# A change to a kernel

A Trainium2 kernel in Tile. Each change is traced through the code before it is run; then its result is given, and at the end why.

## The inputs

From the reference program:

~~~python
D_MODEL = 1024
BATCH = 1
SEQ = 2048
DEPTH = 1
D_INNER = D_MODEL
HEAD_DIM = 64
N_HEADS = D_INNER // HEAD_DIM
N_MIXERS = 2
GRID_W = 64
NA_ROWS = 8
NA_COLS = 16
NA_QBLOCK = 16
NA_KBLOCK = NA_QBLOCK + NA_COLS
DIL_PAIRS = ((128, 1), (512, 4), (2048, 16))
N_DIL_GROUPS = len(DIL_PAIRS)
RMS_EPS = 1e-6
NEG_INF = -1e30
kernel_name = "hybrid_natten_dilated_encoder"
_drawn_inputs = setup_inputs
def setup_inputs(seed: int = 0) -> dict:
    key = jax.random.key(seed)
    ks = jax.random.split(key, 10)
    f32 = jnp.float32
    n_in_a = 4 * D_INNER
    n_in_b = (3 * N_DIL_GROUPS + 1) * D_INNER
    return {
        "x": jax.random.normal(ks[0], (BATCH, SEQ, D_MODEL), f32),
        "norm_0": 1.0 + 0.02 * jax.random.normal(ks[1], (D_MODEL,), f32),
        "w_in_0": jax.random.normal(ks[2], (D_MODEL, n_in_a), f32) * D_MODEL ** -0.5,
        "rpb_0": 0.02 * jax.random.normal(ks[3], (N_HEADS, 2 * NA_ROWS - 1, 2 * NA_COLS - 1), f32),
        "w_out_0": jax.random.normal(ks[4], (D_INNER, D_MODEL), f32) * D_INNER ** -0.5,
        "norm_1": 1.0 + 0.02 * jax.random.normal(ks[5], (D_MODEL,), f32),
        "w_in_1": jax.random.normal(ks[6], (D_MODEL, n_in_b), f32) * D_MODEL ** -0.5,
        "w_out_1": jax.random.normal(ks[7], (D_INNER, D_MODEL), f32) * D_INNER ** -0.5,
        "norm_f": 1.0 + 0.02 * jax.random.normal(ks[8], (D_MODEL,), f32),
    }
def setup_inputs(seed=0):
    import zlib
    import numpy as np
    out = dict(_drawn_inputs(seed))
    spreads = {}
    factors = {'norm_0': 8.0, 'rpb_0': 24.106, 'norm_f': 8.985}
    for name, (base, spread) in spreads.items():
        noise = np.random.default_rng([zlib.crc32(name.encode()), seed]).standard_normal(out[name].shape)
        drawn = base * np.exp(spread * noise) if base else spread * noise
        out[name] = __import__('jax').numpy.asarray(drawn.astype(out[name].dtype))
    for name, factor in factors.items():
        out[name] = (out[name] * factor).astype(out[name].dtype)
    return out
~~~

## The kernel

This version passes the check below. Parts that the changes do not touch are left out, as marked.

~~~python
from contextlib import ExitStack
import numpy as np
import concourse.bass as bass
import concourse.tile as tile
from concourse import mybir
from concourse._compat import with_exitstack
from concourse.masks import make_identity
F32 = mybir.dt.float32
F32R = mybir.dt.float32r
BF16 = mybir.dt.bfloat16
I32 = mybir.dt.int32
AF = mybir.ActivationFunctionType
# ... lines 13 to 15 left out
S, D, H, HD = 2048, 1024, 16, 64
# ... lines 17 to 27 left out
PLAIN = 6
# ... lines 29 to 35 left out
MASK_ALL = sum(sum(n) for n in MASK_N[:2])
LAST_ALL = sum(MASK_N[2])
KINDS = {"q": 0, "k": 4, "v": 8, "g": 12}
def mask_table():
    out = []
    for t, (u0, u1) in enumerate(TYPE_ROWS):
        T = (0, 1, 3)[t]
        for c, (v0, v1) in enumerate(TYPE_COLS):
            C = (0, 1, 3)[c]
# ... lines 45 to 59 left out
def build(ctx, tc, x, xr, xt, wg, rpb, last, w_out, n0, nf, masks, out):
# ... lines 61 to 76 left out
    qp = pool("qp", 2)
    vp = pool("vp", 2)
    vhalf = []
    def vh(shape, dt, nm):
# ... lines 81 to 84 left out
    sp = pool("sp", 2)
    xp = pool("xp", 8)
    mkp = pool("mkp", 1)
    pt = pool("pt", 1)
    mp = pool("mp", 10)
    ep = pool("ep", 2)
# ... lines 91 to 93 left out
    lp = pool("lp", 1)
# ... lines 95 to 103 left out
    for _ in range(8):
# ... lines 105 to 115 left out
    def rsqrt(y, m, n):
# ... lines 117 to 120 left out
        for _ in range(3):
# ... lines 122 to 132 left out
    def load_item(it):
# ... lines 134 to 138 left out
        elif kind == "w":
# ... lines 140 to 142 left out
    def use_item(it):
# ... lines 144 to 149 left out
        elif kind == "w":
# ... lines 151 to 252 left out
    def consume(n, asked=False, turn=False):
        for _ in range(n):
# ... lines 255 to 284 left out
    def must(*keys):
        assert all(k in written for k in keys), keys
        for n in range(len(later) - 1, -1, -1):
            if later[n][1] in keys:
                for _ in range(n + 1):
# ... lines 290 to 295 left out
    def give(kind, hp, c, t, bank_=False):
# ... lines 297 to 300 left out
        to, at = (lambda o: lay(kind, o), of(kind, t)) if bank_ else (lambda o: o, t)
        if kind == "g":
            sg = ev([128, 512], F32, "sg")
            nc.scalar.activation(to(sg), at, AF.Tanh, scale=0.5)
            nc.vector.scalar_tensor_tensor(to(sg), to(sg), 1.0, at, op0=OP.add, op1=OP.mult)
            store(("g", hp, c), 12, lambda: nc.sync.dma_start(sgd[hp][:, s], sg))
            return
        if bank_:
            t = ev([128, 512], F32, kind)
            nc.scalar.activation(to(t), at, AF.Copy, scale=HD ** -0.5 if kind == "q" else 1.0)
        elif kind == "q":
# ... lines 312 to 337 left out
    order7 = (1, 6, 2, 7, 5, 4, 3)
    uses = {1: ("A11", "B11"), 2: ("A12", "B21"), 3: ("S4", "B22"), 4: ("A22", "T4"),
            5: ("S1", "T1"), 6: ("S2", "T2"), 7: ("S3", "T3")}
    quarter = {"A11": 0, "A12": 1, "A21": 2, "A22": 3}
    def seven_products(us, c0, X1, also):
        seq = [(n, P) for n in range(len(us)) for P in order7]
        last = len(us) - 1
        A, F, B, U = {}, {}, {}, {}
        made = [0]
        def load_w(n, f):
            A[n, f] = raw([128, 512], F32, "raw")
            k, j = us[n]
            b = 512 * quarter[f]
            nc.sync.dma_start(A[n, f], wg[KINDS[k] + j, :, b:b + 512])
        def form(n, P):
            src = A[n, uses[P][0]]
# ... lines 354 to 356 left out
        def sum_(n, f):
            a, b, o = {"S1": ("A21", "A22", OP.add), "S2": ("S1", "A11", OP.subtract),
                       "S3": ("A11", "A21", OP.subtract), "S4": ("A12", "S2", OP.subtract)}[f]
            A[n, f] = xp([128, 512], F32, "s") if f in ("S1", "S2") else A[n, {"S3": "A21", "S4": "A12"}[f]]
            nc.vector.tensor_tensor(A[n, f], A[n, a], A[n, b], o)
# ... lines 362 to 374 left out
        def keep(n):
            kind = us[n][0]
            U[n, 1] = ep([128, 512], F32, "p1")
            nc.scalar.activation(lay(kind, U[n, 1]), of(kind, B[n, 1]), AF.Copy)
        def add(n, i, P):
            kind = us[n][0]
            U[n, i] = xp([128, 512], F32, "u")
            nc.vector.tensor_tensor(lay(kind, U[n, i]), of(kind, B[n, P]), lay(kind, U[n, 1]), OP.add)
# ... lines 383 to 389 left out
        def ahead(i, lead=6):
            n, j = divmod(i, 7)
            if j == 5 and n + 2 <= last:
                for f in ("A21", "A22", "A11"):
                    load_w(n + 2, f)
            if j == 0 and n + 1 <= last:
                load_w(n + 1, "A12")
            while made[0] < len(seq) and made[0] <= i + lead:
                form(*seq[made[0]])
                made[0] += 1
            f = {0: "S1", 1: "S2", 2: "S3", 4: "S4"}.get(j)
            if f and n + 1 <= last:
                sum_(n + 1, f)
        def run():
            then = []
            for i, (n, P) in enumerate(seq):
# ... lines 406 to 410 left out
                elif P == 6:
                    add(n, "2", 6)
                elif P == 2:
# ... lines 414 to 417 left out
                elif P == 7:
                    add(n, "3", 7)
                elif P == 5:
                    out_(n, 1, c0 + 1, 5, U[n, "3"], then)
                elif P == 4:
                    out_(n, 1, c0, 4, U[n, 1], then)
                elif P == 3:
                    out_(n, 0, c0 + 1, 3, U[n, "2"], then)
# ... lines 426 to 454 left out
    def split_v(u, a, b, ks=(0, 1), by=None, fresh=True):
        t = VR[u, a, b].rearrange("p (k c) -> p k c", c=256)
        if ks[0] == 0 and (a == 0 if by is None else a == 1) and fresh:
# ... lines 458 to 486 left out
    def stage_one():
        us = [("k", j) for j in range(4)] + [(k, j) for j in range(4) for k in "qg"]
        X1 = {f: [(xs([128, 512], F32R, "h"), xs([128, 512], F32R, "l")) for _ in range(4)]
              for f in ("B12", "B11", "B21", "B22")}
        spot = mkp([128, 3, 512], F32, "spot")
        land = {f: [p([128, n], F32, "land")[:, :512] for _ in range(4)]
                for f, p, n in (("x22", xp, 512), ("x11", vh, 512))}
        land["x12"] = [kp([128, 960], F32, "land")[:, :512] for _ in range(2)] + [xp([128, 512], F32, "land") for _ in range(2)]
        sixth = sixths()
        land["x21"] = [spot[:, k] for k in range(3)] + [lp([128, 512], F32, "land")]
        slots = [(mp, 512)] * 8 + [(sp, 512)] * 2 + sixth[:2] + [(vh, 512)] * 4
        slots += sixth[2:] + [(mp, 512)] * 2 + [(qp, 512)] * 2
        def load(f, k):
            load_x(0, f, k, land[f][k])
        def split(f, t, k, scale=None):
            if f == "T1":
                X1.setdefault(f, []).append((xs([128, 512], F32R, "h"), xs([128, 512], F32R, "l")))
            elif f[0] == "T":
# ... lines 505 to 507 left out
        def load_rows(*hs):
            for t, j in hs:
                rows_in[t, j] = mp([128, 512], F32, "row")
# ... lines 511 to 514 left out
        def also(n, i):
# ... lines 516 to 519 left out
            if m < 8 and i == 2:
                more_rows[m] = xp([128, 512], F32, "row"), xp([128, 512], F32, "row")
# ... lines 522 to 532 left out
            if (n, i) == (-3, 5):
                spot2 = mkp([128, 3, 512], F32, "spot")
                L2["x11"] = [spot2[:, k] for k in range(3)] + [lp([128, 512], F32, "land")]
                for k in range(4):
                    load_x(2, "x11", k, L2["x11"][k])
            if (n, i) == (-2, 2):
                L2["x21"] = [xp([128, 512], F32, "land") for _ in range(4)]
# ... lines 540 to 546 left out
            if n == 0:
                if i == 0:
                    for a, b in ((0, 0), (1, 0), (0, 1)):
                        load_v0(0, a, b)
                    X2["B11"] = [(xs([128, 512], F32R, "h"), xs([128, 512], F32R, "l")) for _ in range(4)]
                    for k in (0, 1):
                        split_to(*X2["B11"][k], L2["x11"][k], None)
                elif i == 1:
                    for a, b in ((1, 1), (0, 2), (1, 2)):
                        load_v0(0, a, b)
                    for k in (2, 3):
                        split_to(*X2["B11"][k], L2["x11"][k], None)
                    split_v(0, 0, 0)
                    split_v(0, 1, 0)
                elif i == 2:
                    X2["B21"] = [(xs([128, 512], F32R, "h"), xs([128, 512], F32R, "l")) for _ in range(4)]
                    split_v(0, 0, 1)
                elif i == 3:
                    split_v(0, 1, 1)
                    L2["x12"] = [vh([128, 512], F32, "land") for _ in range(4)]
# ... lines 567 to 570 left out
                elif i in (4, 5):
                    for k in (0, 1) if i == 4 else (2, 3):
                        split_to(*X2["B21"][k], L2["x21"][k], None)
# ... lines 574 to 581 left out
        load_x(0, "x11", 0, land["x11"][0], parts_[0])
        nc.scalar.activation(onesr, ones, AF.Copy)
        load_v0(0, 1, 0, cols=parts_[0])
        load_x(0, "x11", 0, land["x11"][0], parts_[1])
# ... lines 586 to 588 left out
        for b in (1, 2, 3):
            for j in range(2):
                for a in range(2):
                    if b == 1:
                        load_v0(0, a, b, cols=parts_[j])
                    elif j == 0:
# ... lines 595 to 602 left out
        for k in range(NK):
            if k == 0:
                for h in range(2):
                    if h == 0:
                        split_v(0, 1, 0, (0,), nc.vector)
                    split_to(*(t[:, parts_[h]] for t in X1["B11"][0]), land["x11"][0][:, parts_[h]], gain("x11", 0))
                    if h == 0:
                        split_v(0, 0, 0, (0,), fresh=False)
                    values_of(X1, 0, (2 * h, 2 * h + 1), (0,))
                continue
            elif k == 1:
                split_v(0, 0, 0, (1,))
                split_v(0, 1, 0, (1,))
            elif k in (2, 3):
                split_v(0, 0, 1, (k - 2,))
                split_v(0, 1, 1, (k - 2,))
            elif k % 2 == 0:
# ... lines 620 to 622 left out
            split("B" + f[1:], land[f][k % 4], k % 4, f)
            values_of(X1, 0, (0, 1, 2, 3), (k,))
        for k in range(4):
            split("B12", land["x12"][k], k, "x12")
# ... lines 627 to 631 left out
        for k in range(4):
            split("B22", land["x22"][k], k, "x22")
# ... lines 634 to 655 left out
        for k in range(4):
            y = ev([128, 512], F32, "y")
            a, b, c = land["x11"][k], land["x12"][k], land["x22"][k]
# ... lines 659 to 668 left out
        def t4():
            for k in range(4):
                d = land["x21"][k]
                nc.vector.scalar_tensor_tensor(d, d, gain("x21", k), land["x11"][k], op0=OP.mult, op1=OP.subtract)
        def some(f, x, *ks):
            return lambda: [split(f, land[x][k], k) for k in ks]
        def slot(*is_):
            return lambda: [ahead(i, -1) for i in is_]
        def t1(*ks):
            return lambda: [split("T1", land["x12"][k], k, "x11") for k in ks]
        v = lambda t: lambda: evac_v(1, t, ps[t])
        tile_v(4, some("T2", "x11", 0, 1, 2, 3))
        tile_v(5, v(4), t4, slot(-9), some("T3", "x22", 0, 1))
        tile_v(6, v(5), some("T3", "x22", 2, 3), slot(-8, -7))
# ... lines 683 to 698 left out
    def stage_two():
        x12, x11, x21 = L2["x12"], L2["x11"], L2["x21"]
        x22 = [xp([128, 512], F32, "land") for _ in range(4)]
        sixth = sixths()
        for k in range(4):
            load_x(2, "x22", k, x22[k])
        slots = {"T2": [(mp, 512)] * 8,
                 "T3": [(sp, 512)] * 2 + sixth[:5] + [(lp, 512)],
                 "T4": [(vh, 512)] * 4 + [(mp, 512)] * 2 + [sixth[5], (qp, 512)]}
        def also(n, i):
            if n == 0:
                if i == 0:
                    load_ahead()
                    load_e(0, 0, xp)[0]()
                elif i == 1:
                    load_e(0, 0, xp)[1]()
                    load_masks()
                elif i == 2:
                    for f in load_e(order[1][0], 0, homes=accs):
# ... lines 718 to 735 left out
        def block(f, x, *ks):
            def g():
                if f not in X2:
                    X2[f] = [(xs([128, 512], F32R, "h"), xs([128, 512], F32R, "l")) for _ in range(4)]
# ... lines 740 to 769 left out
        def t1(*ks):
            def g():
                for k in ks:
                    split_to(*X2["B12"][k], x12[k], None)
                X2["T1"] = X2["B12"]
            return g
        pair(0, (8, 9), both(w(0, 3), lambda: spread_rstd(3)), both(lw(1, 0), block("B12", x12, 0, 1)), block("B12", x12, 2, 3),
             block("B22", x22, 0, 1))
        pair(0, (10, 11), both(v(0, 8, 9), block("B22", x22, 2, 3)), t123(0), t123(1), lw(1, 1))
# ... lines 779 to 782 left out
        pair(1, (14,), both(v(1, 13), form("T3", x22, 0)), form("T3", x22, 1))
        pair(1, (15,), both(v(1, 14), lambda: ahead(-9, -1)), form("T3", x22, 2), form("T3", x22, 3))
# ... lines 785 to 789 left out
        for k in range(4):
            hh[k, 2], hl[k, 2] = X2["B11"][k]
            hh[k, 3], hl[k, 3] = X2["B12"][k]
            hh[4 + k, 2], hl[4 + k, 2] = X2["B21"][k]
            hh[4 + k, 3], hl[4 + k, 3] = X2["B22"][k]
# ... lines 795 to 814 left out
    KT, VT, QT, EM, SG, E = {}, {}, {}, {}, {}, {}
# ... lines 816 to 833 left out
    def load_q(p, T):
        must(("q", p, T))
        def queries():
            QT[p, T] = qp([128, 512], F32, "q")
# ... lines 838 to 845 left out
    def load_sg(p, T):
        must(("g", p, T))
        SG[p, T] = sp([128, 512], F32, "sgt")
        nc.sync.dma_start(SG[p, T], sgd[p][:, T * 512:T * 512 + 512])
    def load_e(p, ty, pool_=None, homes=None):
        r0, r1 = (4, 15) if ty == 0 else (0, 15)
        def rows(s):
            t = (homes[s] if homes else (pool_ or ep)([128, 512], F32, "e"))[:, :480]
            E[p, s] = t.rearrange("p (u v) -> p u v", v=32)
            nc.sync.dma_start(t[:, r0 * 32:r1 * 32], rpb[2 * p + s][:, r0 * 32:r1 * 32])
        return [lambda: rows(0), lambda: rows(1)]
    def bias(p, ty, cty):
# ... lines 858 to 861 left out
        for s in range(2):
            t = mp([128, 512], F32, "em")[:, :n]
            EM[p, ty, cty, s] = t
            (nc.gpsimd if attending[0] or not s else nc.vector).tensor_tensor(
                sh(t), E[p, s][:, u0 + 4:u1 + 4, v0 + 8:v1 + 8].rearrange("p u (s v) -> p s u v", v=8), sh(MK[0][:, m0:m0 + n]), OP.add)
    def load_last(p):
        if p % 2:
            ts = [mp([128, 512], F32, "em") for _ in range(6)]
        else:
            m = mkp([128, 1536], F32, "em")
            e = [ep([128, 512], F32, "em") for _ in range(2)]
            ts = [m[:, :288], m[:, 288:576], m[:, 576:960], m[:, 960:1344], e[0], e[1]]
        fs = []
        at = 0
        for cty, n in enumerate(MASK_N[2]):
            for s in range(2):
                EM[p, 2, cty, s] = t = ts.pop(0)[:, :n]
                fs.append(lambda t=t, a=at, n=n, s=s: nc.sync.dma_start(t, last[2 * p + s, :, a:a + n]))
            at += n
        return fs
    X, PT, O, ST = {}, {}, {}, {}
    def scores(i, between=None):
# ... lines 884 to 896 left out
        for j, (C, pst) in enumerate(got):
            n = (r1 - r0) * width(C)
            X[i, C] = [xp([128, 512], F32, f"x{s}")[:, :n] for s in range(2)]
# ... lines 900 to 923 left out
    def places(m):
        p, T = order[m]
        put, at = {}, [1024, 1024]
        for C in range(4):
# ... lines 928 to 932 left out
            for blk in part:
                for s in range(2):
                    h = blk[2] // 64
                    put[C, blk[0], s, h] = at[h]
                    at[h] += 64
        return put
    def turns(m):
# ... lines 940 to 949 left out
        for b in range(2):
# ... lines 951 to 965 left out
            for n in range(max(len(l) for l in lists)):
                for h in range(2):
                    if n < len(lists[h]):
                        o, C, s, at = lists[h][n]
                        q = slice(64 * h, 64 * h + 64)
                        nc.tensor.transpose(banks_[o // 512, h][:k, o % 512:o % 512 + 64], X[2 * m + b, C][s][q, at:at + k], ident[q, q])
# ... lines 972 to 974 left out
    def values(i):
# ... lines 976 to 983 left out
        for C in cs:
            X.pop((i, C))
            full, part = split(C)
            for b, (strip, _, q0, nq) in enumerate(full + part):
                for s in range(2):
                    h = slice(q0 // 64, (q0 + nq) // 64)
                    at = put[C, strip, s, h.start]
                    to = o[s * 64:s * 64 + 64, C * 128 + q0:C * 128 + q0 + nq]
                    nc.tensor.matmul(to.rearrange("d (h q) -> d h q", q=64) if nq > 64 else to,
                                     vt[:k, strip, s * 64:s * 64 + 64], t[:k, h, at:at + 64] if nq > 64 else t[:k, h.start, at:at + 64],
                                     start=b == 0, stop=b == len(full + part) - 1, skip_group_check=True)
        if cs[1] == 3:
            del VT[p, T]
            og = ev([128, 512], F32, "og")
            nc.vector.tensor_tensor(og, o, SG.pop((p, T)), OP.mult)
            def keep():
                nc.sync.dma_start(ogd[T][:, :, slot(T, p)], og.rearrange("p (i q) -> p i q", i=4))
                written.add(("og", p, T))
                stored_at[p, T] = clock[0]
            store(("og", p, T), 4, keep)
    late = {}
    def late_loads():
        for j in range(2):
            nc.sync.dma_start(accs[j], bass.AP(tensor=nf.tensor, offset=nf.offset + 512 * j,
                                               ap=[[0, 128], [1, 512]]))
            store(("nf", j), 36, lambda j=j: nc.scalar.activation(accs[j], accs[j], AF.Copy, scale=float(D) ** 0.5 * NF_SCALE))
        late["nf"] = accs
    RES, G, Y = {}, {}, {}
    tiles = S // 128
    def og_ready(n):
        T = n // 4
        return all(("og", p, T) in written and clock[0] - stored_at[p, T] >= 12 for p in range(NP))
    def load_og(n):
        T, i = divmod(n, 4)
        must(*[("og", p, T) for p in range(NP)])
        G[n] = t = wp([128, NK, 128], F32, "ograw")
        nc.sync.dma_start(t, ogd[T][:, i])
    def load_res(n, j):
        RES[n, j] = rbp([128, 512], F32, "xr")
        nc.sync.dma_start(RES[n, j], x[n * 128:n * 128 + 128, 512 * j:512 * j + 512])
    def split_og(n):
        t = G[n]
        state["event"] = clock[0]
        h, l = wp([128, NK, 128], F32R, "gh"), wp([128, NK, 128], F32R, "gl")
        for j in range(2):
            s = slice(4 * j, 4 * j + 4)
            nc.scalar.activation(h[:, s], t[:, s], AF.Copy)
            nc.vector.tensor_tensor(l[:, s], t[:, s], h[:, s].bitcast(F32), OP.subtract)
        G[n] = [(h[:, i], l[:, i]) for i in range(NK)]
    squared = [0]
    def add_rows(n, j, ps):
        xr = RES.pop((n, j))
        state["event"] = clock[0]
        if n not in Y:
            Y[n] = [None, None], tiny.tile([128, 8], F32, name="st3")
        y, st = (raw if j and n < 3 else ev)([128, 512], F32, "y"), Y[n][1]
        Y[n][0][j] = y
        if n == tiles - 1:
            cut = [slice(0, 256), slice(256, 512)] if j else [slice(0, 512)]
            for s in cut:
                nc.vector.tensor_tensor(y[:, s], ps[:, s], xr[:, s], OP.add)
            for k, s in enumerate(cut):
                to = st[:, (j if k == 0 else 5):(j if k == 0 else 5) + 1]
                nc.scalar.activation(xr[:, s], y[:, s], AF.Square, scale=0.5 ** 0.5, accum_out=to)
            if j == 0:
                nc.vector.tensor_scalar(st[:, 6:7], st[:, 0:1], 0.5 * D * EPS, None, op0=OP.add)
                nc.scalar.activation(st[:, 7:8], st[:, 6:7], AF.Sqrt)
            else:
                nc.vector.tensor_scalar(st[:, 7:8], st[:, 1:2], st[:, 6:7], None, op0=OP.add)
            w = ev([128, 512], F32, "yw")
            nc.vector.scalar_tensor_tensor(w, y, 0.5 ** 0.5 / NF_SCALE, late["nf"][j], op0=OP.mult, op1=OP.mult)
            Y[n][0][j] = w
            squared[0] += 1
            return
        nc.vector.tensor_tensor(y, ps, xr, OP.add)
        def square():
            nc.scalar.activation(xr, y, AF.Square, scale=0.5 ** 0.5, accum_out=st[:, j:j + 1])
            squared[0] += 1
        store(("y", n, j), 5, square)
    def finish(n):
        y, st = Y[n]
        h, r, a = st[:, 2:3], st[:, 3:4], st[:, 4:5]
        def root():
            if n == tiles - 1:
# ... lines 1068 to 1074 stand in the diff
                nc.vector.tensor_scalar(r, r, 0.5 ** 0.5 / NF_SCALE, None, op0=OP.mult)
                return
            nc.vector.tensor_scalar(h, st[:, 0:1], st[:, 1:2], 0.5 * D * EPS, op0=OP.add, op1=OP.add)
            nc.vector.tensor_scalar(a.bitcast(I32), h.bitcast(I32), 1, None, op0=OP.arith_shift_right)
            nc.vector.tensor_scalar(r.bitcast(I32), a.bitcast(I32), -1, 0x5EDFFFF9, op0=OP.mult, op1=OP.add)
            nc.vector.scalar_tensor_tensor(a, r, h, r, op0=OP.mult, op1=OP.mult)
            nc.vector.scalar_tensor_tensor(r, a, 0.5 * ROOT[1], r, op0=OP.subtract, op1=OP.mult)
            nc.vector.scalar_tensor_tensor(a, r, h, r, op0=OP.mult, op1=OP.mult)
            nc.vector.scalar_tensor_tensor(a, a, 10 / (3 * ROOT_K), a, op0=OP.subtract, op1=OP.mult)
            nc.vector.scalar_tensor_tensor(r, a, 5 / ROOT_K ** 2, r, op0=OP.add, op1=OP.mult)
        def scale():
            if n == tiles - 1:
                nc.scalar.activation(y[0], y[0], AF.Copy, scale=r)
                nc.vector.tensor_scalar(y[1], y[1], r, None, op0=OP.mult)
            else:
                for j in range(2):
                    nc.vector.scalar_tensor_tensor(y[j], y[j], r, late["nf"][j], op0=OP.mult, op1=OP.mult)
        def send():
            for j in range(2):
                (nc.scalar if n == tiles - 1 and j == 0 else nc.sync).dma_start(
                    out[n * 128:n * 128 + 128, 512 * j:512 * j + 512], y[j])
        if ended[0]:
            store(("y", n), 12, root)
            store(("y", n), 24, scale)
            store(("y", n), 44, send)
        else:
            roots.append((clock[0] + 8, n, root, scale, send))
    roots = []
    ended = [False]
    def run_roots(most=99):
        while roots and most and (roots[0][0] <= clock[0] or ended[0]):
            most -= 1
            _, n, root, scale, send = roots.pop(0)
            root()
            store(("y", n), 18, scale)
            store(("y", n), 36, send)
    turns_ = [(0, 0), (1, 0), (2, 0), (0, 1), (1, 1), (2, 1)] + [(n, j) for n in range(3, PLAIN) for j in range(2)]
    place = {}
    for k, (n, j) in enumerate(turns_):
        place.setdefault(n, k)
    ready = dict(loaded=2, split=1, res=RES_EARLY)
    def rows_due():
        n = ready["split"]
        return (n < ready["loaded"] and "turn" in ready and place[n] <= ready["turn"] + 3 and now() - late["loaded_at"][n] >= 40 \
                and sum(1 if hasattr(g, "rearrange") else 2 for g in G.values()) <= 6)
    def split_rows():
        n = ready["split"]
        if rows_due():
            split_og(n)
            ready["split"] += 1
            return True
    def outputs():
        loaded_at = late["loaded_at"] = {0: -1e9, 1: -1e9}
        def more_rows():
            load_res(*turns_[ready["res"]])
            ready["res"] += 1
        def ahead(k, i=0):
            n = ready["loaded"]
            if n < PLAIN and place[n] <= k + 4 and og_ready(n):
                load_og(n)
                loaded_at[n] = now()
                ready["loaded"] += 1
            if ready["res"] < min(squared[0] + RES_BUFS, k + 3, len(turns_)):
                more_rows()
            n = ready["split"]
            ready["turn"] = k
            if ended[0] and n < ready["loaded"] and place[n] <= k + 2 and now() - loaded_at[n] >= 28:
                split_og(n)
                ready["split"] += 1
        for k, (n, j) in enumerate(turns_):
            while n >= ready["loaded"]:
                ahead(k)
                if n >= ready["loaded"]:
                    yield None
            while n >= ready["split"]:
                split_og(ready["split"])
                ready["split"] += 1
            p = bank(512, "po")
            who = {slot(n // 4, q): q for q in range(NP)}
            for i in range(NK):
                gh, gl = G[n][i]
                q = who[i]
                while (q, j) not in woh:
                    consume(1, True)
                if k < 6 and i % 2 == 0:
                    consume(1)
                nc.tensor.matmul(p, gh, woh[q, j], start=(i == 0), stop=False)
                yield 1
                nc.tensor.matmul(p, gl, woh[q, j], start=False, stop=False)
                yield 1
                nc.tensor.matmul(p, gh, wol[q, j], start=False, stop=(i == NK - 1))
                yield 1
                ahead(k, i)
            while k >= ready["res"]:
                more_rows()
            add_rows(n, j, p)
            if j == 1:
                del G[n]
                finish(n)
    PAIRS = [(n, n + 1) for n in range(PLAIN, tiles - 2, 2)] + [(tiles - 1, tiles - 2)]
    A, F, B, U, R, T4 = {}, {}, {}, {}, {}, {}
    quarters = {"B11": (0, 0), "B12": (0, 1), "B21": (1, 0), "B22": (1, 1)}
    def load_quarter(f, k, to):
        r, c = quarters[f]
        R[f, k] = to
        nc.sync.dma_start(to, w_out[(4 * r + k) * 128:(4 * r + k + 1) * 128, c * 512:c * 512 + 512])
# ... lines 1181 to 1191 stand in the diff
            nc.gpsimd.tensor_tensor(R["B11", k], R["B12", k], R["B11", k], OP.subtract)
    def sums_T23(ks):
        for k in ks:
            nc.gpsimd.tensor_tensor(R["B12", k], R["B22", k], R["B12", k], OP.subtract)
            nc.gpsimd.tensor_tensor(R["B22", k], R["B22", k], R["B11", k], OP.subtract)
    def sum_T4():
        for k in range(4):
            nc.vector.tensor_tensor(R["B21", k], R["B21", k], R["B22", k], OP.subtract)
    TF = {}
    plain_of = {"B11": (0, 0), "B21": (1, 0), "B22": (1, 1)}
    def split_quarter(f, homes):
        src = {"T1": "B11", "T2": "B22", "T3": "B12", "T4": "B21"}[f]
        TF[f] = []
        for k in range(4):
            h, l = homes.pop(0), homes.pop(0)
            t, h, l = R[src, k], h() if callable(h) else h, l() if callable(l) else l
            nc.scalar.activation(h, t, AF.Copy)
            nc.vector.tensor_tensor(l, t, h.bitcast(F32), OP.subtract)
            TF[f].append((h, l))
    def fresh(p, n=512):
        return lambda: p([128, n], F32R, "t")[:, :512]
    def load_rows_of(m, f):
        n, half = PAIRS[m][int(f[1]) - 1], int(f[2]) - 1
        T, i = divmod(n, 4)
        must(*[("og", p, T) for p in range(NP) if slot(T, p) // 4 == half])
        A[m, f] = raw([128, 512], F32, "raw")
        nc.sync.dma_start(A[m, f].rearrange("p (k q) -> p k q", k=4), ogd[T][:, i, 4 * half:4 * half + 4])
    def form_rows(m, P):
        src = A[m, uses[P][0]]
        F[m, P] = t = wp([128, 2, 512], F32R, "f")
        nc.scalar.activation(t[:, 0], src, AF.Copy)
        nc.vector.tensor_tensor(t[:, 1], src, t[:, 0].bitcast(F32), OP.subtract)
# ... lines 1224 to 1231 stand in the diff
        nc.sync.dma_start(RES[n, k], x[n * 128:n * 128 + 128, 512 * k:512 * k + 512])
    def rows_product(m, P):
        n0, n1 = PAIRS[m]
        if P in (1, 6, 5):
            B[m, P] = bank(512, "py")
            for Q in {1: (2,), 6: (7, 4), 5: (3,)}[P]:
                B[m, Q] = B[m, P]
        t = F.pop((m, P))
        f = uses[P][1]
        for k in range(4):
            c = slice(k * 128, k * 128 + 128)
            xh, xl = TF[f][k]
            for i, (a, b) in enumerate(((0, xh), (0, xl), (1, xh))):
                nc.tensor.matmul(B[m, P], t[:, a, c], b, start=P in (1, 6, 5) and k == 0 and i == 0, stop=k == 3 and i == 2,
# ... lines 1246 to 1252 stand in the diff
        elif P in (6, 7):
            U[m, P] = xp([128, 512], F32, "u")
            nc.vector.tensor_tensor(U[m, P], B[m, P], U[m, 1], OP.add)
            to = (n0, 1) if P == 6 else (n1, 1)
            r = RES.pop(to)
            nc.gpsimd.tensor_tensor(U[m, P], U[m, P], r, OP.add)
            RES[to] = U[m, P]
            if P == 7:
                r = RES.pop((n1, 0))
                nc.gpsimd.tensor_tensor(U[m, 1], U[m, 1], r, OP.add)
                RES[n1, 0] = U[m, 1]
        elif P == 5:
            add_rows(n1, 1, B[m, 5])
        elif P == 4:
            add_rows(n1, 0, B[m, 4])
            finish(n1)
        else:
            add_rows(n0, 1, B[m, 3])
            finish(n0)
# ... lines 1272 to 1315 stand in the diff
                    for f, a in sorted(todo.pop(d), key=lambda e: e[0] is form_rows):
                        f(*a)
    cycles = len(order)
    dense, end_of_it = 16.5, 24
    amount = [dense] * 25
    first = 16
    amount[0] -= first / 2
    amount[1] += first
    for m in range(8, 24):
        amount[m] += 1.5 if m % 2 == 0 else -1.5
    calm_debt = 3
    amount += [(96 * (12 - len(units_two)) + 48 * PLAIN - sum(amount) - first - end_of_it) / (cycles - 25)] * (cycles - 25) + [end_of_it]
    fill = projections()
    outs = outputs()
    credit = [0.0]
    alive = [True]
    def feed(n, calm=0):
        credit[0] += n
        while credit[0] > 0 or credit[0] > -calm_debt and clock[0] - state["event"] < calm:
            if alive[0]:
                got = next(fill, None)
                if got is None:
                    alive[0] = False
                    continue
            else:
                got = next(outs, None)
                if got is None:
                    due(max(credit[0], 0.0))
                    credit[0] = min(credit[0], 0.0)
                    return
            credit[0] -= got
            due(got)
    def later_loads(fs, lag, step):
        for k, f in enumerate(fs):
            store(("load",), lag + k * step, f)
    def all_loads():
        while any(e[1][0] == "load" for e in later):
            later.pop(0)[2]()
    def next_sums(m):
        return next((n for n in range(m + 1, cycles) if order[n][1] < 2), None)
    def begin(m):
        all_loads()
        quiet[0] = False
        if m >= 1:
# ... lines 1360 to 1369 stand in the diff
            nx = order[m + 1]
            later_loads([load_q(*nx), load_k(*nx)], 7, 5)
            if nx[1] == 3:
                later_loads(load_last(nx[0]), 3, 1.5)
        if m == 0:
            bias(0, 0, 2)
            tables(1, 0, 1)
    def tables(m, *ctys):
        p, T = order[m]
        for cty in ctys:
            bias(p, ROW_TYPE[T], cty)
    pair_steps = range(10, 24, 2)
    stage_one()
    stage_two()
    attending[0] = True
    for m in range(cycles + 1):
        a = amount[m] - 8
        begin(m)
        feed(8)
        if m:
            due_here = []
            quiet[0] = True
            if a < 12 and m > 8 and m % 2:
                normalise(2 * m - 1, True, lambda: due_here.append(split_rows() or consume(1, turn=True)))
# ... lines 1394 to 1402 stand in the diff
                run_roots(1)
            for k in range(3):
                if m == 1 and k == 2:
                    pass
                elif a > 12 or not any(due_here) and (k < 1 or k < 2 and m > 8 and m % 2 == 0):
                    got = split_rows()
                    due_here.append(got)
                    if not got:
                        consume(1, turn=True)
                    elif a < 12 and m % 2 == 0 and len(items) - state["used"] == 8:
                        feed(a * 0.2)
                        consume(1, turn=True)
                feed(a * 0.2)
        else:
# ... lines 1417 to 1422 stand in the diff
            first_sums = m + 2 if m + 2 in pair_steps else m + 1 if sums and m + 1 not in pair_steps else None
            if first_sums:
                after = tiny.tile([128, 12], F32, name="st")
                nc.gpsimd.tensor_scalar(after[:88, 0:1], PT[m - 1][:88, 1, 0:1], ones[:88, 0:1], 1.0, op0=OP.mult, op1=OP.mult)
                tables(first_sums, 0, 1)
# ... lines 1428 to 1436 stand in the diff
            if m == 0:
                feed(first)
            scores(2 * m + 1, lambda: normalise(2 * m))
            if m == 0:
                consume(2, turn=True)
# ... lines 1442 to 1447 stand in the diff
                for f in load_e(order[n][0], ROW_TYPE[order[n][1]], homes=accs if n >= 8 and n % 4 == 0 else None):
                    f()
        if m == 20:
            late_loads()
    ended[0] = quiet[0] = True
# ... lines 1453 to 1460 stand in the diff
    import concourse.bacc as _bacc
    import ml_dtypes
    from concourse.bass_utils import run_bass_kernel_spmd as _run
    x = np.asarray(inputs["x"]).reshape(S, D)
    xp = x.reshape(4, 8, 8, 8, D).transpose(0, 2, 1, 3, 4).reshape(S, D)
    xc = x.reshape(ROWS, 8, 8, D).transpose(0, 2, 1, 3).reshape(S, D)
    pad = np.zeros((H, RPB_ROWS, RPB_W), np.asarray(inputs["rpb_0"]).dtype)
    pad[:, 6:6 + 2 * KH - 1, :2 * KW - 1] = np.asarray(inputs["rpb_0"])
    pad = pad.reshape(H, -1)
    spread = np.stack([pad[:, (9 - r) * RPB_W + 7 - c:][:, :480] for h in range(0, 16, 8) for r in range(8) for c in range(h, h + 8)],
                      axis=1)
    masks = mask_table()
    u0, u1 = TYPE_ROWS[2]
    last, at = [], MASK_ALL
    for (v0, v1), n in zip(TYPE_COLS, MASK_N[2]):
        t = spread.reshape(H, 128, 15, 32)[:, :, u0 + 4:u1 + 4, v0 + 8:v1 + 8]
        t = t.reshape(H, 128, u1 - u0, (v1 - v0) // 8, 8).transpose(0, 1, 3, 2, 4).reshape(H, 128, n)
        last.append(np.where(masks[:, at:at + n] == 0, t, np.float32(NEG)))
        at += n
    w = np.asarray(inputs["w_in_0"]).reshape(NK, 128, NU, 256).transpose(2, 1, 0, 3)
    wg = np.array([w[u] if KINDS["v"] <= u < KINDS["g"] else w[u].reshape(128, NK, 2, 128).transpose(0, 2, 1, 3).reshape(128, NK, 256)
                   for u in range(NU)]).reshape(NU, 128, 2 * D)
    arrays = {
        "x": np.ascontiguousarray(xp),
        "xr": np.ascontiguousarray(xc),
        "xt": np.ascontiguousarray(xc.T),
        "wg": np.ascontiguousarray(wg),
        "rpb": np.ascontiguousarray(spread),
        "last": np.ascontiguousarray(np.concatenate(last, axis=2)),
        "w_out": np.ascontiguousarray(np.asarray(inputs["w_out_0"])),
        "n0": np.ascontiguousarray(np.asarray(inputs["norm_0"]).reshape(NK, 128).T),
        "nf": np.ascontiguousarray(np.asarray(inputs["norm_f"])),
        "masks": masks[:, :MASK_ALL].astype(ml_dtypes.bfloat16),
    }
    nc = _bacc.Bacc("TRN2", target_bir_lowering=False, num_devices=1, dynamic_dma_scratch_size=2048)
    args = [nc.dram_tensor(f"in_{n}_dram", a.shape, mybir.dt.from_np(a.dtype), kind="ExternalInput").ap()
            for n, a in arrays.items()]
    args.append(nc.dram_tensor("out_0_dram", (S, D), F32, kind="ExternalOutput").ap())
    with tile.TileContext(nc) as tc:
        build(tc, *args)
    r = _run(nc, [{f"in_{n}_dram": a for n, a in arrays.items()}], core_ids=[0])
    y = r.results[0]["out_0_dram"].reshape(4, 8, 8, 8, D).transpose(0, 2, 1, 3, 4)
    return np.ascontiguousarray(y).reshape(1, S, D)
~~~

## The check

Each version is built for the chip and then run in the instruction-level simulator with its race detector on. The run must end, and the outputs must be finite and agree with the reference within bounds. A version can fail by a data race, a semaphore race, a deadlock, NaN or inf, wrong values, a read of memory that it has not written, or a refusal by the build. The simulator fills memory that was never written with NaN and refuses most reads of bytes that still belong to an earlier tile. Tile gives a tile its slot at its first write; tiles of one tag take their slots in the order in which the code first writes them, while other ready work may be reordered; a deadlock over slots is found when the kernel is built. The race detector takes semaphore waits and drains, with what follows from them, as order. Queue order serves between TensorE's matmuls and transposes, except in the row-tile case below; on another engine it does not order a compute instruction's write after an earlier compute instruction's read, whatever the distance. It also counts as data races, when nothing orders them, two engines on one PSUM bank and 32-partition quadrant, reads included; two matmuls from different row tiles of one tiling mode into one bank and quadrant; and two Pool instructions in which different Q7 cores both read or both write the same 16 partitions, the cores being counted from each operand's start partition. A wait on an engine's compute instruction covers its earlier compute instructions. Most reads of SBUF or PSUM bytes last written under another tensor's name are refused, padding included.

## Change 1, to the kernel above

~~~diff
--- before.py
+++ after.py
@@ -1068,7 +1068,7 @@
                 nc.scalar.activation(h, st[:, 5:6], AF.Sqrt, bias=st[:, 7:8], scale=1.0)
                 nc.vector.reciprocal(r, h)
                 return
-            if ended[0]:
+            if n >= PLAIN:
                 nc.vector.tensor_scalar(h, st[:, 0:1], st[:, 1:2], 0.5 * D * EPS, op0=OP.add, op1=OP.add)
                 nc.scalar.activation(h, h, AF.Sqrt)
                 nc.vector.reciprocal(r, h)
@@ -1181,11 +1181,11 @@
     def land_first():
         spot = mkp([128, 3, 512], F32, "land")
         homes = [spot[:, i] for i in range(3)] + [kp([128, 960], F32, "land")[:, :512]]
-        homes += [mp([128, 512], F32, "land") for _ in range(4)] + [qp([128, 512], F32, "land"), sp([128, 512], F32, "land")]
-        which = [(f, k) for f in ("B12", "B11") for k in range(4)] + [("B22", 0), ("B22", 1)]
+        homes += [mp([128, 512], F32, "land") for _ in range(4)] + [p([128, 512], F32, "land") for p in (qp, sp, lp)]
+        which = [(f, k) for f in ("B12", "B11") for k in range(4)] + [("B22", k) for k in range(3)]
         return [lambda w=w, h=h: load_quarter(*w, h) for w, h in zip(which, homes)]
     def land_rest():
-        for w in [("B22", 2), ("B22", 3)] + [("B21", k) for k in range(4)]:
+        for w in [("B22", 3)] + [("B21", k) for k in range(4)]:
             load_quarter(*w, mp([128, 512], F32, "land"))
     def sum_T1():
         for k in range(4):
@@ -1224,8 +1224,8 @@
     def sum_rows(m, f):
         a, b, o = {"S1": ("A21", "A22", OP.add), "S2": ("S1", "A11", OP.subtract),
                    "S3": ("A11", "A21", OP.subtract), "S4": ("A12", "S2", OP.subtract)}[f]
-        A[m, f] = xp([128, 512], F32, "s") if f in ("S1", "S2") else A[m, {"S3": "A21", "S4": "A12"}[f]]
-        nc.gpsimd.tensor_tensor(A[m, f], A[m, a], A[m, b], o)
+        A[m, f] = xp([128, 512], F32, "s") if f in ("S1", "S2") else A[m, {"S3": "A21", "S4": "S2"}[f]]
+        nc.vector.tensor_tensor(A[m, f], A[m, a], A[m, b], o)
     def load_rest_of(m, j, k):
         n = PAIRS[m][j]
         RES[n, k] = (qp if (j, k) == (1, 0) else rbp)([128, 512], F32, "xr")
@@ -1246,7 +1246,7 @@
                                  skip_group_check=True)
                 due(1)
         if P == 1:
-            U[m, 1] = ep([128, 512], F32, "p1")
+            U[m, 1] = (xp if m == 2 else ep)([128, 512], F32, "p1")
             nc.scalar.activation(U[m, 1], B[m, 1], AF.Copy)
         elif P == 2:
             add_rows(n0, 0, B[m, 2])
@@ -1272,44 +1272,42 @@
     def rows_by_seven():
         for f, (r, c) in plain_of.items():
             TF[f] = [(woh[4 * r + k, c], wol[4 * r + k, c]) for k in range(4)]
-        seq = [(0, 1), (1, 1), (0, 2), (1, 2)] + [(m, P) for m in (0, 1) for P in order7 if P not in (1, 2)]
-        seq += [(m, P) for m in range(2, len(PAIRS)) for P in order7]
+        E = 3
+        seq = [(m, P) for P in (1, 2) for m in range(E)] + [(m, P) for m in range(E) for P in order7 if P not in (1, 2)]
+        seq += [(m, P) for m in range(E, len(PAIRS)) for P in order7]
         at = {s: i for i, s in enumerate(seq)}
         todo = {}
         def on(i, f, *a):
             todo.setdefault(i, []).append((f, a))
         for i, s in enumerate(seq):
-            if i >= 4:
+            if i >= 2 * E:
                 on(i - 3, form_rows, *s)
         for m in range(len(PAIRS)):
-            s = at[m, 6] if m < 2 else at[m, 1]
-            first = s - (5 if m == 1 else 7)
-            if m:
-                if m == 1:
-                    names = ((first, "A21"), (first, "A22"))
-                else:
-                    names = ((first, "A21"), (first, "A22"), (first + 2, "A11"), (first + 3, "A12"))
-                for i, f in names:
-                    on(i, load_rows_of, m, f)
-                for i, f in ((2, "S1"), (2, "S2"), (2, "S3"), (3, "S4")) if m == 1 else ((4, "S1"), (4, "S2"), (5, "S3"), (7, "S4")):
-                    on(first + i, sum_rows, m, f)
-            for d, j, k in ((-2, 0, 1), (-2, 0, 0), (-1, 1, 1), (0, 1, 0)):
-                if m > 1:
-                    on(s + d, load_rest_of, m, j, k)
-                elif (j, k) != (0, 0) and (m, j, k) != (0, 0, 1):
-                    on(s + d, load_rest_of, m, j, k)
-        for f in ("S1", "S2", "S3", "S4"):
-            sum_rows(0, f)
-        sum_T4()
+            s = at[m, 6] - (m >= E)
+            loads = {0: (), 1: ((-7, "A21"), (-6, "A22")), 2: ((-7, "A21"), (-6, "A22"), (-6, "A11"), (-6, "A12"))}
+            for d, f in loads.get(m, ((-7, "A21"), (-7, "A22"), (-6, "A11"), (-4, "A12"))):
+                on(s + d, load_rows_of, m, f)
+            for d, f in ((-4, "S1"), (-4, "S2"), (-3 if m < E else -2, "S3"), (-2 if m < E else -1, "S4")):
+                on(s + d, sum_rows, m, f)
+            rest = ((-3, 1, 0), (-2, 0, 1), (-1, 1, 1)) if m == 0 else ((-3, 1, 0), (-3, 0, 1), (-2, 1, 1)) if m < E else                 ((-2, 0, 1), (-2, 0, 0), (-1, 1, 0), (0, 1, 1))
+            for d, j, k in rest:
+                on(s + d, load_rest_of, m, j, k)
+        for f in ("A21", "A22"):
+            load_rows_of(0, f)
+        for m in range(E):
+            load_rest_of(m, 0, 0)
         split_quarter("T2", [a[k, 1] for k in range(4) for a in (woh, wol)])
         sixth = sixths()
-        split_quarter("T3", [fresh(lp)] + [fresh(vh)] * 2 + [fresh(sp)] + sixth[:4])
         for i, (m, P) in enumerate(seq):
             rows_product(m, P)
             if i == 0:
+                split_quarter("T3", [fresh(lp)] + [fresh(vh)] * 2 + [fresh(sp)] + sixth[:4])
+            if i == 3:
                 spot = mkp([128, 3, 512], F32R, "t1")
                 split_quarter("T1", [spot[:, j] for j in range(3)] + [fresh(kp, 960)] + sixth[4:6] + [fresh(vh)] * 2)
             if i == 1:
+                sum_T4()
+            if i == 5:
                 split_quarter("T4", [fresh(mp)] * 6 + [fresh(kp, 960), fresh(mp)])
             for d in sorted(todo):
                 if d <= i:
@@ -1360,10 +1358,9 @@
             later_loads([lambda: load_sg(*order[m - 1])], 1, 0)
         if m == cycles - 1:
             later_loads(land_first(), 1, 0.7)
+            later_loads([lambda f=f, i=i: load_rows_of(i, f) for i in (2, 0, 1) for f in ("A11", "A12")], 10, 0.5)
         if m == cycles:
             later_loads([land_rest], 4, 0)
-            later_loads([lambda f=f, i=i: load_rows_of(i, f) for f in ("A11", "A12") for i in range(2)], 6, 0.5)
-            later_loads([lambda f=f: load_rows_of(0, f) for f in ("A21", "A22")], 10, 0.5)
         if m < cycles:
             later_loads([lambda: load_v(*order[m])], 4, 0)
         if m + 1 < cycles:
@@ -1394,9 +1391,7 @@
             else:
                 normalise(2 * m - 1, True)
             if m == cycles:
-                sum_T1()
-                sums_T23(range(2))
-                sums_T23(range(2, 4))
+                sums_T23(range(1, 4))
             if a > 12:
                 run_roots()
             elif not rows_due():
@@ -1417,6 +1412,9 @@
             feed(a * 0.6)
         quiet[0] = False
         feed(a * 0.4, 8 if a > 12 else 4)
+        if m == cycles:
+            for n in range(3):
+                form_rows(n, 1)
         sums = next_sums(m) == m + 1
         if m:
             turns(m - 1)
@@ -1428,9 +1426,11 @@
         if m == cycles:
             all_loads()
             feed(6)
-            for s in ((0, 1), (1, 1), (0, 2), (1, 2)):
-                form_rows(*s)
+            for n in range(3):
+                form_rows(n, 2)
         else:
+            if m == cycles - 1:
+                sum_T1()
             scores(2 * m)
             if sums:
                 tables(m + 1, 2)
@@ -1442,6 +1442,8 @@
         if m:
             values(2 * m - 2)
             values(2 * m - 1)
+        if m == cycles - 1:
+            sums_T23((0,))
         runs[0] += 1
         for n in range(2, 24):
             if n < 8 and m == n - 2 or n == 8 and m == 5 or n in pair_steps and m == n - 3:
@@ -1453,8 +1455,6 @@
     store(("roots",), 8, run_roots)
     while next(outs, 0) != 0:
         due(1)
-    for e in ((0, 0, 0), (1, 0, 0), (0, 0, 1)):
-        load_rest_of(*e)
     rows_by_seven()
     due(1e9)
 def kernel(**inputs):
~~~

### Trace

1. The hunks in order:
 - `root`: the Sqrt branch now tests `n >= PLAIN`.
 - `land_first`: adds an `lp` home for `("B22", 2)`; `land_rest` drops to five `mp` tiles.
 - `sum_rows`: S4 is written into S2's tile, on VectorE instead of GpSimd.
 - `U[2, 1]` goes to `xp`.
 - `rows_by_seven`: `E = 3` pairs start together, with a new timetable for loads, sums and residuals. The T3 split moves after product 0, `sum_T4` after product 1, the T1 split after 3 and the T4 split after 5.
 - `begin`: the A11/A12 loads move to `cycles - 1`.
 - `sum_T1` and `sums_T23((0,))` run in cycle 31; `form_rows` runs for three pairs instead of two.
 - Three `load_rest_of` calls move inside `rows_by_seven`.

2. Sequence. `PLAIN` = 6 and 16 tiles give five pairs: (6,7), (8,9), (10,11), (12,13), (15,14). The indices are P1 at 0-2 and P2 at 3-5. Products 6,7,5,4,3 take 6-10 for m=0, 11-15 for m=1 and 16-20 for m=2. m=3 starts at 21 and m=4 at 28. The six forms before the loop match the skip `i >= 2 * E`, and the first queued form is (0,6) at 3.

3. Does S4 overwrite S2 before its form reads it?
 - m=0, s=6: S1 and S2 at 2, S3 at 3, form (0,6) at 3, S4 at 4, form (0,3) at 7.
 - m=2, s=16: S1 and S2 at 12, form (2,6) at 13, S4 at 14.
 - m=3, at[3,6]=22, s=21: S2 at 17, form (3,6) at 19, S4 at 20, form (3,3) at 24.
 S2 is always formed first. The sort on `e[0] is form_rows` puts forms after sums of the same trip, and S3 at 3 comes before form (0,7) at 4. A12 is now untouched when P2 is formed. Out equal to in1 is elementwise on one VectorE instruction, with SBUF operands of one shape, and Tile tracks the ScalarE read as WAR. Closed.

4. Is every A loaded before its reader?
 - m=0: A21 and A22 before the loop, S1 at 2.
 - m=1: 4 and 5, S1 at 7.
 - m=2: A21 at 9; A22 and the second A11 and A12 at 10; S1 at 12.
 - m=3: 14, 14, 15, 17; S1 at 17, form (3,1) at 18, form (3,2) at 20.
 Raw slots, taking six as a trial: A21(0) and A22(0) reuse pair 2's early tiles, whose forms are already emitted. A21(1) at 4 follows S3(0) at 3, and A22(1) at 5 follows S4(0) at 4. A12(3) at 17 follows form (2,4) at 16. No load there waits on a later product.

5. Can `load_rows_of` run in cycle 31? `must` asserts the `og` keys of T=1 (row 6) and T=2 (rows 8 and 10). `order` is left out. The `pair_steps` range 10..22, the 25 dense amounts and `load_last` for T==3 all fit T=3 filling the last eight cycles, so T=1 and T=2 are then stored. Rows 14 and 15 are loaded in the final loop, after all attention.

6. Are the B quarters loaded when `sum_T1` reads them? `land_first` has lags 1 to 8, and cycle 31 feeds 8 plus its share before the call `if m == cycles - 1: sum_T1()`. `sums_T23((0,))` needs B22,0, which is in the same list. `sums_T23(range(1, 4))` needs B22,3 from `land_rest` at lag 4, after `feed(8)`. T1 precedes T23 for every k. Closed.

7. Does lp close a slot cycle? `pool("lp", 1)` now holds R["B22",2], read by T23, the T2 split and `sum_T4`. T3's first home is `fresh(lp)`, and its split is now emitted before `sum_T4`. So T3's first activation must wait for a VectorE instruction that stands later. Does that later one depend on T3? `sum_T4` reads B21 and B22 only. B21's `mp` tiles wait for the last em tiles, whose readers are in cycle 31. Nothing leads back to T3, and other ready work may be scheduled ahead, so `sum_T4` can run first. It would close into a cycle only with a rigid VectorE order, which Tile does not impose. This is the riskiest point.

8. Other homes:
 - `mp`, 10 slots: B11 ×4, B22,3 and B21 ×4 make 9. At the T4 split B11 (T1 split at 3) and B22,3 are free, so six tiles fit; the seventh takes B21,0's slot, already split.
 - `mkp` and `kp`: T1's spot follows T3's reads of B12.
 - `qp`: (1,0) residuals at 3, 8 and 13 for m=0..2, then at 20 and 27. B22,0's slot is freed by `sum_T4` after product 1, and the first residual's at product 7.
 - T2 overwrites `woh[k, 1]`, the B12 quarter, which is absent from `plain_of`.

9. Are T splits ready? T2 before 6, T3 before 7, T1 (after 3) before 8, T4 (after 5) before 9. Yes.

10. PSUM. Three P1 banks stay open until P2 at 3, 4 and 5. Each group has its own bank, so the first matmul's start flag, which the Trainium skill says clears only its own bank and quadrants, does not touch the others. The depth of `bank` is left out. P1's copy into U precedes P2 by Tile's bank tracking.

11. `xp`, 8 slots. U[2,1] lives from 2 to 20. The first seven takers are U[2,1], S1/S2(0), U(0,6), U(0,7), S1/S2(1); then U(1,6) at 11 and U(1,7) at 12. S1(0) is free after form (0,5) at 5 and S2(0) after 7, so the free pool has room without U[2,1]'s slot. With `ep` at 2, m=0 and m=1 fill it; m=3 follows m=0's release.

12. `wp`: the first three forms are emitted after 24 units of the last amount, the length of row turn (5,1). Row 5 is therefore split before, and F tiles do not starve an unsplit plain row.

13. Residuals: m=0..2 (0,0) are loaded before the loop. m=0's others come at 3, 4 and 5, used at 6, 7 and later. m=3's come at 19, 19, 20, 21, used at 22, 23 and 24. All four keys exist per pair.

14. `root`: rows below 6 ending after `ended` now take the integer-shift path that plain rows already use, with its scale in `NF_SCALE`. Rows 6 and up keep Sqrt with the final scale. Values hold.

15. Forecast: no race, unwritten read or changed value is found. The riskiest new access is T3's write into lp while `sum_T4` still needs B22,2; `R["B21", k], R["B21", k], R["B22", k]` closes it, since that read depends on nothing from T3. The unseen bank depth and a slot deadlock remain the residual doubt. A pass is the likelier result.

Verdict before the run: it passes the check (chance of passing: 71 in 100).

### Result

The version deadlocked.

~~~text
DeadlockException: Deadlock detected!
Tile t_11127 (needed by I-11129, InstActivation from kernel.py::1208) is waiting for a slot of tag 'lp' of pool 'lp' (bufs=1); all of that tag's slots are held by land_10721.
If the tiles on a line above must be live at the same time, raise bufs= for their tag or give some of them another tag.
  line 1499, in kernel: with tile.TileContext(nc) as tc:
~~~

## Trying a fix

Step 7 names this fault but clears it. Tile t_11127, first written by activation I-11129 at line 1208, is T3's `fresh(lp)`; land_10721 is `R["B22", 2]`, in the only slot (bufs=1). Its last reader, `sum_T4`, must be emitted before T3's split.

~~~diff
--- before.py
+++ after.py
@@ -1302,10 +1302,9 @@
             rows_product(m, P)
             if i == 0:
+                sum_T4()
                 split_quarter("T3", [fresh(lp)] + [fresh(vh)] * 2 + [fresh(sp)] + sixth[:4])
             if i == 3:
                 spot = mkp([128, 3, 512], F32R, "t1")
                 split_quarter("T1", [spot[:, j] for j in range(3)] + [fresh(kp, 960)] + sixth[4:6] + [fresh(vh)] * 2)
-            if i == 1:
-                sum_T4()
             if i == 5:
                 split_quarter("T4", [fresh(mp)] * 6 + [fresh(kp, 960), fresh(mp)])
~~~

With `sum_T4` first, every reader of `R["B22", 2]` stands before the tile that takes its slot, so the wait on lp looks back only. The sum still follows T2's split and the B21 loads, and precedes T4's split, so no value changes. No tile is added. A second slot wait could show among the three open pairs, in ev, rbp or raw, whose depths are left out; that is the main doubt. Chance of passing: 77 in 100.

The patched version passed the check.

The run confirms the order: with `sum_T4()` before T3's split the build ends and the check passes; it was not run on a chip. The patch cures the fault and gives up only the later place of `sum_T4()`, after product 1. The cause's "must be emitted before T3's split" is too strong: another home for `("B22", 2)`, such as `mp` in the old `land_rest`, would also free `lp`. That was not run.

## Why change 1 failed

Tile frees a slot after all accessors of the tile in it. In a pool of one slot, a new tile's first write therefore waits for the old tile's last reader, and that reader has to be reachable. Here the code wrote it one product later, and the build found no order that let it go first. The message shows that `land_10721` still held the slot, and moving the reader up lets the build end. What in the scheduler kept the reader back is not shown.

Before the change, `land_first` put no quarter of `w_out` in `lp`, and `sum_T4()` preceded every `split_quarter` call.

On a chip. The build stops while the instructions are being ordered, so no program exists and nothing reaches a chip.

The trace in hindsight. Step 7 found the right pair and closed it wrongly. It said "`sum_T4` can run first. It would close into a cycle only with a rigid VectorE order, which Tile does not impose." That other ready work may be reordered was taken as a promise that this reader would be moved ahead. Step 15 repeated it: the line `R["B21", k], R["B21", k], R["B22", k]` shows that `sum_T4` needs no T3 data, not that it is placed before the split.

Four printed facts were enough to forecast the risk: `pool("lp", 1)`, the new `lp` home of `("B22", 2)` in `land_first`, `fresh(lp)` as T3's first home at `i == 0`, and `sum_T4()` at `i == 1`. The patched version differs in that order alone, and it passes.

To carry over. When a change puts a tile under a tag with `bufs=1`, list every reader of it and check that all are emitted before the next tile of that tag is first written. With more slots, make the same check for the tile that has to take its slot because no other is free. Do not count on the scheduler to bring a later reader forward.
